# A change to a kernel

A Trainium2 kernel in Tile. Each change is traced through the code before it is run; then its result is given, and at the end why.

## The inputs

From the reference program:

~~~python
D_MODEL = 1024
BATCH = 1
SEQ = 2048
DEPTH = 2
HEAD_DIM = 64
ATTN_WIDTH = D_MODEL
N_Q_HEADS = ATTN_WIDTH // HEAD_DIM
N_KV_HEADS = N_Q_HEADS // 4
Q_PER_KV = N_Q_HEADS // N_KV_HEADS
KV_WIDTH = N_KV_HEADS * HEAD_DIM
WINDOW = 128
ATTN_BLOCK = 128
D_INNER = D_MODEL
SSM_HEAD_DIM = 64
N_SSM_HEADS = D_INNER // SSM_HEAD_DIM
N_SSM_GROUPS = 2
SSM_HEADS_PER_GROUP = N_SSM_HEADS // N_SSM_GROUPS
D_STATE = 128
CONV_WIDTH = 4
CHUNK = 128
CONV_CH = D_INNER + 2 * N_SSM_GROUPS * D_STATE
MIX_WIDTH = ATTN_WIDTH + D_INNER
IN_SPLITS = tuple(int(s) for s in np.cumsum([ATTN_WIDTH, KV_WIDTH, KV_WIDTH, ATTN_WIDTH, D_INNER, CONV_CH]))
IN_WIDTH = IN_SPLITS[-1] + N_SSM_HEADS
DEEPNORM_ALPHA = (2.0 * DEPTH) ** 0.25
DEEPNORM_BETA = (8.0 * DEPTH) ** -0.25
LN_EPS = 1e-5
RMS_EPS = 1e-5
kernel_name = "hybrid_swa_sink_ssd_deepnorm"
_drawn_inputs = setup_inputs
def setup_inputs(seed: int = 0) -> dict:
    key = jax.random.key(seed)
    ks = jax.random.split(key, 12)
    f32 = jnp.float32
    x = jax.random.normal(ks[0], (BATCH, SEQ, D_MODEL), f32)
    w_in = jax.random.normal(ks[1], (DEPTH, D_MODEL, IN_WIDTH), f32) * D_MODEL ** -0.5
    conv_w = jax.random.normal(ks[2], (DEPTH, CONV_WIDTH, CONV_CH), f32) * CONV_WIDTH ** -0.5
    conv_b = jax.random.normal(ks[3], (DEPTH, CONV_CH), f32) * 0.02
    dt0 = jnp.exp(jax.random.uniform(ks[4], (DEPTH, N_SSM_HEADS), f32) * (jnp.log(0.1) - jnp.log(0.001)) + jnp.log(0.001))
    dt_bias = dt0 + jnp.log(-jnp.expm1(-dt0))
    a_log = jnp.log(jax.random.uniform(ks[5], (DEPTH, N_SSM_HEADS), f32, 1.0, 16.0))
    d_skip = 1.0 + 0.1 * jax.random.normal(ks[6], (DEPTH, N_SSM_HEADS), f32)
    ssm_norm_w = 1.0 + 0.02 * jax.random.normal(ks[7], (DEPTH, D_INNER), f32)
    sinks = jax.random.normal(ks[8], (DEPTH, N_Q_HEADS), f32)
    w_out = jax.random.normal(ks[9], (DEPTH, MIX_WIDTH, D_MODEL), f32) * (MIX_WIDTH ** -0.5 * DEEPNORM_BETA)
    ln_g = 1.0 + 0.02 * jax.random.normal(ks[10], (DEPTH, D_MODEL), f32)
    ln_b = 0.02 * jax.random.normal(ks[11], (DEPTH, D_MODEL), f32)
    return {"x": x, "w_in": w_in, "conv_w": conv_w, "conv_b": conv_b, "dt_bias": dt_bias,
            "a_log": a_log, "d_skip": d_skip, "ssm_norm_w": ssm_norm_w, "sinks": sinks,
            "w_out": w_out, "ln_g": ln_g, "ln_b": ln_b}
def setup_inputs(seed=0):
    import zlib
    import numpy as np
    out = dict(_drawn_inputs(seed))
    spreads = {}
    factors = {'conv_b': 5.864, 'ssm_norm_w': 8.0, 'sinks': 67.087}
    for name, (base, spread) in spreads.items():
        noise = np.random.default_rng([zlib.crc32(name.encode()), seed]).standard_normal(out[name].shape)
        drawn = base * np.exp(spread * noise) if base else spread * noise
        out[name] = __import__('jax').numpy.asarray(drawn.astype(out[name].dtype))
    for name, factor in factors.items():
        out[name] = (out[name] * factor).astype(out[name].dtype)
    return out
~~~

## The kernel

This version passes the check below.

~~~python
from contextlib import ExitStack
import numpy as np
import concourse.bass as bass
import concourse.tile as tile
from concourse import mybir
from concourse.masks import make_identity
from concourse._compat import with_exitstack
F32 = mybir.dt.float32
F32R = mybir.dt.float32r
BF16 = mybir.dt.bfloat16
U8 = mybir.dt.uint8
AF = mybir.ActivationFunctionType
ALU = mybir.AluOpType
AX = mybir.AxisListType
P = 128
D = 1024
SEQ = 2048
DEPTH = 2
CH = 512
NCH = SEQ // CH
NB = CH // P
KT = D // P
ALPHA = (2.0 * DEPTH) ** 0.25
EPS = 1e-5
NEG = -1.0e30
WP = 512
GB = 1
@with_exitstack
def trunk(ctx, tc, a):
    nc = tc.nc
    PS = bass.MemoryType.PSUM
    const = ctx.enter_context(tc.tile_pool(name="const", bufs=1))
    lay = ctx.enter_context(tc.tile_pool(name="lay", bufs=2))
    xp = ctx.enter_context(tc.tile_pool(name="xp", bufs=1))
    wp = ctx.enter_context(tc.tile_pool(name="wp", bufs=3))
    ap_ = ctx.enter_context(tc.tile_pool(name="attn", bufs=2))
    sp = ctx.enter_context(tc.tile_pool(name="ssm", bufs=1))
    tp = ctx.enter_context(tc.tile_pool(name="tmp", bufs=2))
    sm = ctx.enter_context(tc.tile_pool(name="small", bufs=2))
    dram = ctx.enter_context(tc.tile_pool(name="dram", bufs=1, space=bass.MemoryType.DRAM))
    ps_acc = ctx.enter_context(tc.tile_pool(name="ps_acc", bufs=4, space=PS))
    ps_cm = ctx.enter_context(tc.tile_pool(name="ps_cm", bufs=2, space=PS))
    ps_mx = ctx.enter_context(tc.tile_pool(name="ps_mx", bufs=2, space=PS))
    def bank(pool, name):
        return pool.tile([P, 512], F32, name=name, tag="bank")
    h_dram = [dram.tile([CH, D], F32, name=f"h{c}") for c in range(NCH)]
    def w_load(src, n):
        t = wp.tile([P, WP], F32, name="wr")
        t = t[:, 0:n]
        nc.sync.dma_start(out=t if len(src.shape) == 2 else t.rearrange("p (k n) -> p k n", k=src.shape[1]), in_=src)
        return t
    ident = const.tile([P, P], F32, name="ident")
    make_identity(nc, ident)
    triu = const.tile([P, P], F32, name="triu")
    nc.sync.dma_start(out=triu, in_=a["triu"])
    triq = const.tile([P, P], F32, name="triq")
    nc.vector.tensor_scalar(out=triq, in0=triu, scalar1=0.25, scalar2=None, op0=ALU.mult)
    ones = const.tile([P, P], F32, name="ones")
    nc.vector.memset(ones, 1.0)
    low = const.tile([P, P], U8, name="low")
    nc.vector.tensor_copy(out=low, in_=w_load(a["low"], P))
    dh = const.tile([P, 16], F32, name="dh")
    nc.sync.dma_start(out=dh, in_=a["dh"])
    selc = const.tile([P, NB, P], F32R, name="selc")
    selc_f = w_load(a["selc"], 512)
    nc.vector.tensor_copy(out=selc, in_=selc_f.rearrange("p (c l) -> p c l", c=NB))
    zero = wp.tile([P, WP], F32, name="wr")[:, 0:192]
    nc.vector.memset(zero, 0.0)
    mhalf = const.tile([P, NB], F32, name="mhalf")
    nc.vector.memset(mhalf, -0.5)
    vw = []
    for i in range(3):
        pair = []
        for s in "hl":
            t = const.tile([P, 192], F32R, name=f"vw{s}{i}")
            nc.vector.tensor_copy(out=t, in_=zero)
            pair.append(t)
        vw.append(pair)
    kcar = [const.tile([P, 2, P], F32R, name=f"kc{i}") for i in range(4)]
    state = [const.tile([P, 512], F32, name=f"st{i}") for i in range(2)]
    halo = const.tile([P, 12, 3], F32, name="halo")
    cnt = {"w": 0, "vw": 0}
    def split(dst_h, dst_l, src, eng):
        if eng == "act":
            nc.scalar.copy(out=dst_h, in_=src)
        elif eng == "pool":
            nc.gpsimd.tensor_copy(out=dst_h, in_=src)
        else:
            nc.vector.tensor_copy(out=dst_h, in_=src)
        nc.vector.tensor_tensor(out=dst_l, in0=src, in1=dst_h.bitcast(F32), op=ALU.subtract)
    def w_split(dsrc, n, scale=None):
        src = w_load(dsrc, n)
        h = wp.tile([P, WP], F32R, name="wh")
        l = wp.tile([P, WP], F32R, name="wl")
        hs, ls = h[:, 0:n], l[:, 0:n]
        if scale is None:
            cnt["w"] += 1
            split(hs, ls, src, "act")
        else:
            nc.scalar.activation(out=hs, in_=src, func=AF.Copy, scale=scale)
            nc.vector.scalar_tensor_tensor(out=ls, in0=src, scalar=scale, in1=hs.bitcast(F32),
                                           op0=ALU.mult, op1=ALU.subtract)
        return hs, ls
    def layer_consts(L):
        c = {}
        t = lay.tile([P, 64], F32, name="rows")
        nc.sync.dma_start(out=t, in_=a["rows"][L])
        c["dtb"] = t[:, 0:16]
        c["aexp"] = lay.tile([P, 16], F32, name="aexp")
        nc.scalar.activation(out=c["aexp"], in_=t[:, 16:32], func=AF.Exp)
        c["dsk"] = lay.tile([P, 16], F32, name="dsk")
        nc.vector.tensor_scalar(out=c["dsk"], in0=t[:, 32:48], scalar1=0.5, scalar2=None, op0=ALU.mult)
        c["nsink"] = lay.tile([P, 16], F32, name="nsink")
        nc.vector.tensor_scalar(out=c["nsink"], in0=t[:, 48:64], scalar1=-1.0, scalar2=None, op0=ALU.mult)
        c["conv"] = lay.tile([P, 12, 5], F32, name="conv")
        nc.sync.dma_start(out=c["conv"], in_=a["conv"][L])
        c["nw"] = lay.tile([P, 8], F32, name="nw")
        nc.sync.dma_start(out=c["nw"], in_=a["nw"][L])
        return c
    def x_tiles():
        xh = [xp.tile([P, 4, CH], F32R, name=f"xh{i}") for i in range(2)]
        xl = [xp.tile([P, 4, CH], F32R, name=f"xl{i}") for i in range(2)]
        return xh, xl
    def stage_x(L, c):
        xh, xl = x_tiles()
        if L == 0:
            for k in range(KT):
                src = w_load(a["xT"][c][:, k, :], CH)
                split(xh[k // 4][:, k % 4, :], xl[k // 4][:, k % 4, :], src, "act")
        else:
            for b in range(NB):
                for kk in range(2):
                    r = w_load(h_dram[c][b * P:(b + 1) * P, kk * 512:(kk + 1) * 512], 512)
                    ps = bank(ps_mx, "ps_xt")
                    for k in range(4):
                        o = k * P
                        nc.tensor.transpose(out=ps[:, k * P:(k + 1) * P], in_=r[:, o:o + P], identity=ident)
                    pv = ps.rearrange("p (k t) -> p k t", k=4)
                    split(xh[kk][:, :, b * P:(b + 1) * P], xl[kk][:, :, b * P:(b + 1) * P], pv, "act")
        X = [(xh[k // 4][:, k % 4, :], xl[k // 4][:, k % 4, :]) for k in range(KT)]
        racc = []
        for b in range(NB):
            r = xp.tile([P, D], F32, name=f"racc{b}")
            src = a["xtok"][c * CH + b * P:c * CH + (b + 1) * P, :] if L == 0 else h_dram[c][b * P:(b + 1) * P, :]
            nc.sync.dma_start(out=r, in_=src)
            racc.append(r)
        return X, racc
    def proj_cm(X, wsrc, ps):
        for half in range(2):
            wh, wl = w_split(wsrc[:, half * 4:half * 4 + 4, :], 512)
            for kk in range(4):
                k = half * 4 + kk
                xh, xl = X[k]
                s = slice(kk * P, (kk + 1) * P)
                nc.tensor.matmul(out=ps, lhsT=wh[:, s], rhs=xh, start=(k == 0), stop=False)
                nc.tensor.matmul(out=ps, lhsT=wh[:, s], rhs=xl, start=False, stop=False)
                nc.tensor.matmul(out=ps, lhsT=wl[:, s], rhs=xh, start=False, stop=(k == KT - 1))
    def proj_tok(X, banks, k, wh, wl):
        for b in range(NB):
            xh, xl = X[k]
            s = slice(b * P, (b + 1) * P)
            nc.tensor.matmul(out=banks[b], lhsT=xh[:, s], rhs=wh, start=(k == 0), stop=False)
            nc.tensor.matmul(out=banks[b], lhsT=xh[:, s], rhs=wl, start=False, stop=False)
            nc.tensor.matmul(out=banks[b], lhsT=xl[:, s], rhs=wh, start=False, stop=(k == KT - 1))
    def stage_vdt(L, lc, X):
        banks = [bank(ps_acc, "ps_v") for _ in range(NB)]
        for k in range(KT):
            wh, wl = w_split(a["wvdt"][L][:, k, :], 272)
            proj_tok(X, [t[:, 0:272] for t in banks], k, wh, wl)
        vr = []
        dtr = sm.tile([P, NB, 16], F32, name="dtr", bufs=1)
        for b in range(NB):
            nc.vector.tensor_tensor(out=dtr[:, b, :], in0=banks[b][:, 256:272], in1=lc["dtb"], op=ALU.add)
            v = ap_.tile([P, 256], F32, name="vr", bufs=5)
            nc.scalar.copy(out=v, in_=banks[b][:, 0:256])
            vr.append(v)
        x = dtr.rearrange("p b h -> p (b h)")
        def t64(name):
            return sm.tile([P, 64], F32, name=name, bufs=1 if name[:2] in ("sp", "dt") and name not in ("dte", "dth") else 2)
        e, s, s2, q = t64("sp_e"), t64("sp_s"), t64("sp_s2"), t64("sp_q")
        nc.scalar.activation(out=e, in_=x, func=AF.Abs)
        nc.scalar.activation(out=e, in_=e, func=AF.Exp, scale=-1.0)
        nc.vector.tensor_scalar(out=s, in0=e, scalar1=2.0, scalar2=None, op0=ALU.add)
        nc.vector.reciprocal(out=s, in_=s)
        nc.vector.tensor_tensor(out=s, in0=s, in1=e, op=ALU.mult)
        nc.vector.tensor_tensor(out=s2, in0=s, in1=s, op=ALU.mult)
        nc.vector.tensor_scalar(out=q, in0=s2, scalar1=1.0 / 15, scalar2=None, op0=ALU.mult)
        for n in (13, 11, 9, 7, 5, 3):
            nc.vector.scalar_tensor_tensor(out=q, in0=q, scalar=1.0 / n, in1=s2, op0=ALU.add, op1=ALU.mult)
        nc.vector.scalar_tensor_tensor(out=q, in0=q, scalar=1.0, in1=s, op0=ALU.add, op1=ALU.mult)
        nc.vector.tensor_scalar(out=s, in0=x, scalar1=0.0, scalar2=None, op0=ALU.max)
        dt = t64("dt")
        nc.vector.scalar_tensor_tensor(out=dt, in0=q, scalar=2.0, in1=s, op0=ALU.mult, op1=ALU.add)
        da = sm.tile([P, 2, NB, 16], F32, name="da", bufs=1)
        nc.vector.scalar_tensor_tensor(out=da[:, 0], in0=dt.rearrange("p (b h) -> p b h", b=NB), scalar=-1.0,
                                       in1=lc["aexp"].unsqueeze(1).broadcast_to([P, NB, 16]),
                                       op0=ALU.mult, op1=ALU.mult)
        nc.vector.tensor_copy(out=da[:, 1], in_=da[:, 0])
        daf = da.rearrange("p u b h -> p (u b h)")
        ps = bank(ps_mx, "ps_da")
        nc.tensor.matmul(out=ps[:, 0:64], lhsT=triu, rhs=daf[:, 0:64], start=True, stop=True)
        nc.tensor.matmul(out=ps[:, 64:128], lhsT=ones, rhs=daf[:, 0:64], start=True, stop=True)
        nc.tensor.matmul(out=ps[:, 128:256], lhsT=daf, rhs=triu, start=True, stop=True)
        d = {}
        d["nacs"] = t64("nacs")
        nc.vector.tensor_scalar(out=d["nacs"], in0=ps[:, 0:64], scalar1=-1.0, scalar2=None, op0=ALU.mult)
        d["expA"] = t64("expA")
        nc.scalar.activation(out=d["expA"], in_=ps[:, 0:64], func=AF.Exp)
        nc.vector.tensor_scalar(out=d["expA"], in0=d["expA"], scalar1=0.5, scalar2=None, op0=ALU.mult)
        d["cdec"] = t64("cdec")
        nc.scalar.activation(out=d["cdec"], in_=ps[:, 64:128], func=AF.Exp)
        d["dte"] = t64("dte")
        nc.vector.tensor_tensor(out=d["dte"], in0=ps[:, 64:128], in1=d["nacs"], op=ALU.add)
        nc.scalar.activation(out=d["dte"], in_=d["dte"], func=AF.Exp)
        nc.vector.scalar_tensor_tensor(out=d["dte"], in0=d["dte"], scalar=0.25, in1=dt, op0=ALU.mult, op1=ALU.mult)
        d["dth"] = t64("dth")
        nc.vector.tensor_scalar(out=d["dth"], in0=dt, scalar1=0.5, scalar2=None, op0=ALU.mult)
        at = sm.tile([P, P], F32R, name="acsT")
        nc.vector.tensor_copy(out=at, in_=ps[:, 128:256])
        nc.vector.tensor_tensor(out=at[64:128], in0=ps[64:128, 128:256], in1=at.bitcast(F32)[64:128], op=ALU.subtract)
        d["acsT"] = at
        return vr, d
    def stage_k(L, c, pr, X):
        ps = bank(ps_cm, "ps_k")
        proj_cm(X, a["wcm"][L, pr], ps)
        kts = []
        for i in range(2):
            kv = 2 * pr + i
            kt = ap_.tile([P, 2, P + CH], F32R, name="kt", bufs=2)
            kf = kt.bitcast(F32)
            s, o = (slice(0, 64), slice(64, 128)) if i == 0 else (slice(64, 128), slice(0, 64))
            if c > 0:
                nc.gpsimd.tensor_copy(out=kt[:, :, 0:P], in_=kcar[kv].bitcast(F32))
            nc.scalar.copy(out=kt[s, 0, P:], in_=ps[s])
            nc.vector.tensor_tensor(out=kt[s, 1, P:], in0=ps[s], in1=kf[s, 0, P:], op=ALU.subtract)
            nc.scalar.copy(out=kt[o, 0, P:], in_=ps[s])
            nc.vector.tensor_copy(out=kt[o, 1, P:], in_=kf[s, 1, P:])
            nc.gpsimd.tensor_copy(out=kcar[kv], in_=kf[:, :, CH:CH + P])
            kts.append(kt)
        return kts
    def silu2(ps, name, pool, tag, bufs):
        th = tp.tile([P, 512], F32, name="th", bufs=1)
        nc.scalar.activation(out=th, in_=ps, func=AF.Tanh, scale=0.5)
        z = pool.tile([P, 512], F32, name=name, tag=tag, bufs=bufs)
        nc.vector.scalar_tensor_tensor(out=z, in0=th, scalar=1.0, in1=ps, op0=ALU.add, op1=ALU.mult)
        return z
    def proj_a(L, kv, X):
        qs, zs = [], []
        for j in range(2):
            ps = bank(ps_cm, "ps_q")
            proj_cm(X, a["wcm"][L, 2 + kv * 2 + j], ps)
            q = ap_.tile([P, 2, CH], F32R, name="q", bufs=3)
            qf = q.bitcast(F32)
            u, v = slice(0, 64), slice(64, 128)
            nc.scalar.activation(out=q[u, 0], in_=ps[u], func=AF.Copy, scale=0.125)
            nc.scalar.activation(out=q[v, 1], in_=ps[v], func=AF.Copy, scale=0.125)
            nc.vector.scalar_tensor_tensor(out=q[v, 0], in0=ps[u], scalar=0.125, in1=qf[u, 0],
                                           op0=ALU.mult, op1=ALU.subtract)
            nc.vector.scalar_tensor_tensor(out=q[u, 1], in0=ps[v], scalar=0.125, in1=qf[v, 1],
                                           op0=ALU.mult, op1=ALU.subtract)
            qs.append(q)
        for j in range(2):
            ps = bank(ps_cm, "ps_z")
            proj_cm(X, a["wcm"][L, 10 + kv * 2 + j], ps)
            zs.append(silu2(ps, "zsa", ap_, "zsa", 3))
        return qs, zs
    def v_window(v, kv):
        w = vw[cnt["vw"] % 3]
        cnt["vw"] += 1
        s = v[:, kv * 64:(kv + 1) * 64]
        nc.gpsimd.tensor_copy(out=w[0][:, 64:128], in_=s)
        nc.gpsimd.tensor_tensor(out=w[1][:, 64:128], in0=s, in1=w[0].bitcast(F32)[:, 64:128], op=ALU.subtract)
        return w
    def mix_a(L, lc, c, kv, vr, vprev, kt, qs, zs, mixt):
        bias = ap_.tile([P, 4, P], F32, name="bias", bufs=1)
        nc.sync.dma_start(out=bias, in_=a["bias"][kv])
        ns = lc["nsink"][:, kv * 4:kv * 4 + 4]
        wprev = v_window(vprev, kv) if c > 0 else None
        for b in range(NB):
            first = c == 0 and b == 0
            s4 = tp.tile([P, 4, P], F32, name="e4", bufs=3)
            if first:
                nc.gpsimd.memset(s4, NEG)
            blk = slice(b * P, (b + 1) * P)
            for j in range(2):
                ps = bank(ps_mx, "ps_s").rearrange("p (h u k) -> p h u k", h=2, u=2)
                for i in range(2):
                    if first:
                        ko, ks = ps[:, i, 1, :], slice(P, 2 * P)
                    else:
                        ko, ks = ps[:, i].rearrange("p u k -> p (u k)"), slice(b * P, b * P + 2 * P)
                    nc.tensor.matmul(out=ko, lhsT=qs[j][:, i, blk], rhs=kt[:, 0, ks], start=True, stop=False)
                    nc.tensor.matmul(out=ko, lhsT=qs[j][:, i, blk], rhs=kt[:, 1, ks], start=False, stop=True)
                sj = s4[:, 2 * j:2 * j + 2, :]
                if not first:
                    nc.scalar.copy(out=sj, in_=ps[:, :, 0, :])
                nc.vector.copy_predicated(out=sj, mask=low.unsqueeze(1).broadcast_to([P, 2, P]), data=ps[:, :, 1, :])
            m = sm.tile([P, 4], F32, name="m")
            for h in range(4):
                nc.vector.tensor_tensor_reduce(out=s4[:, h, :], in0=s4[:, h, :], in1=bias[:, h, :], scale=1.0,
                                               scalar=-3.0e38, op0=ALU.add, op1=ALU.max, accum_out=m[:, h:h + 1])
            nm = sm.tile([P, 4], F32, name="nm")
            nc.vector.scalar_tensor_tensor(out=nm, in0=m, scalar=-1.0, in1=ns, op0=ALU.mult, op1=ALU.min)
            es = sm.tile([P, 4], F32, name="es")
            nc.vector.tensor_tensor(out=es, in0=nm, in1=ns, op=ALU.subtract)
            nc.scalar.activation(out=es, in_=es, func=AF.Exp)
            den = sm.tile([P, 4], F32, name="den")
            for h in range(4):
                nc.scalar.activation(out=s4[:, h, :], in_=s4[:, h, :], func=AF.Exp, bias=nm[:, h:h + 1],
                                     accum_out=den[:, h:h + 1])
            nc.vector.tensor_tensor(out=den, in0=den, in1=es, op=ALU.add)
            nc.vector.reciprocal(out=den, in_=den)
            nc.vector.scalar_tensor_tensor(out=s4, in0=s4, scalar=0.5, in1=den.unsqueeze(2).broadcast_to([P, 4, P]),
                                           op0=ALU.mult, op1=ALU.mult)
            pt = bank(ps_mx, "ps_pt")
            for h in range(4):
                nc.tensor.transpose(out=pt[:, h * P:(h + 1) * P], in_=s4[:, h, :], identity=ident)
            ph = tp.tile([P, 4, P], F32R, name="fh")
            pl = tp.tile([P, 4, P], F32R, name="fl")
            split(ph, pl, pt.rearrange("p (h q) -> p h q", h=4), "act")
            wcur = v_window(vr[b], kv)
            terms = []
            if not first:
                gh = tp.tile([P, 4, P], F32R, name="gh", bufs=GB)
                gl = tp.tile([P, 4, P], F32R, name="gl", bufs=GB)
                for o, i in ((gh, ph), (gl, pl)):
                    nc.gpsimd.affine_select(out=o, in_=i.bitcast(F32), pattern=[[0, 4], [-1, P]],
                                            compare_op=ALU.is_ge, fill=0.0, base=-1, channel_multiplier=1)
                for i in (ph, pl):
                    nc.gpsimd.affine_select(out=i, in_=i.bitcast(F32), pattern=[[0, 4], [1, P]],
                                            compare_op=ALU.is_ge, fill=0.0, base=0, channel_multiplier=-1)
                terms += [(wprev[0], gh), (wprev[1], gh), (wprev[0], gl)]
            terms += [(wcur[0], ph), (wcur[1], ph), (wcur[0], pl)]
            po = bank(ps_mx, "ps_o")[:, 0:256].rearrange("p (j q) -> p j q", j=2)
            n = 0
            for w, pp in terms:
                for i in range(2):
                    nc.tensor.matmul(out=po, lhsT=w[:, 64 - 64 * i:192 - 64 * i],
                                     rhs=pp[:, i::2, :], start=(n == 0), stop=(n == 2 * len(terms) - 1))
                    n += 1
            t = tp.tile([P, 2, P], F32, name="yy")
            for j in range(2):
                nc.vector.tensor_tensor(out=t[:, j, :], in0=po[:, j, :], in1=zs[j][:, blk], op=ALU.mult)
            e0 = (kv % 2) * 2
            nc.scalar.copy(out=mixt[b][:, 0, e0:e0 + 2, :], in_=t)
            nc.vector.tensor_tensor(out=mixt[b][:, 1, e0:e0 + 2, :], in0=t,
                                    in1=mixt[b].bitcast(F32)[:, 0, e0:e0 + 2, :], op=ALU.subtract)
            wprev = wcur
    def new_mixt():
        return [xp.tile([P, 2, 4, P], F32R, name="mixt", bufs=4) for _ in range(NB)]
    def out_proj(L, grp, mixt, racc, evac, nw=None):
        for dh in range(2):
            banks = [bank(ps_acc, "ps_out") for _ in range(NB)]
            for e in range(4):
                wh, wl = w_split(a["wo"][L, grp, dh][:, e, :], 512, None if nw is None else nw[:, e:e + 1])
                for b in range(NB):
                    mh, ml = mixt[b][:, 0, e, :], mixt[b][:, 1, e, :]
                    nc.tensor.matmul(out=banks[b], lhsT=mh, rhs=wh, start=(e == 0), stop=False)
                    nc.tensor.matmul(out=banks[b], lhsT=mh, rhs=wl, start=False, stop=False)
                    nc.tensor.matmul(out=banks[b], lhsT=ml, rhs=wh, start=False, stop=(e == 3))
            for b in range(NB):
                evac(b, racc[b][:, dh * 512:(dh + 1) * 512], banks[b])
    def proj_s(L, lc, c, g, X, d):
        o = {}
        cl = {}
        xs_tok = sp.tile([P, NB, 512], F32, name="xs_tok")
        bt = [sp.tile([P, NB, P], F32R, name=f"bt{s}") for s in "hl"]
        for i in (4, 5, 0, 1, 2, 3):
            ti = g * 6 + i
            ps = bank(ps_cm, "ps_xbc")
            proj_cm(X, a["wcm"][L, 18 + ti], ps)
            raw = sp.tile([P, CH + 3], F32, name="craw", bufs=2)
            if c == 0:
                nc.gpsimd.memset(raw[:, 0:3], 0.0)
            else:
                nc.gpsimd.tensor_copy(out=raw[:, 0:3], in_=halo[:, ti, :])
            nc.scalar.copy(out=raw[:, 3:], in_=ps)
            nc.gpsimd.tensor_copy(out=halo[:, ti, :], in_=raw[:, CH:CH + 3])
            cw = lc["conv"][:, ti, :]
            acc = sp.tile([P, CH], F32, name="cacc", bufs=2)
            nc.scalar.activation(out=acc, in_=ps, func=AF.Identity, scale=cw[:, 3:4], bias=cw[:, 4:5])
            for j in range(3):
                nc.vector.scalar_tensor_tensor(out=acc, in0=raw[:, j:j + CH], scalar=cw[:, j:j + 1], in1=acc,
                                               op0=ALU.mult, op1=ALU.add)
            th = tp.tile([P, 512], F32, name="th", bufs=1)
            nc.scalar.activation(out=th, in_=acc, func=AF.Tanh, scale=0.5)
            nc.vector.scalar_tensor_tensor(out=acc, in0=th, scalar=1.0, in1=acc, op0=ALU.add, op1=ALU.mult)
            cl[i] = acc
            if i != 5:
                pt = bank(ps_mx, "ps_xt2")
                for b in range(NB):
                    nc.tensor.transpose(out=pt[:, b * P:(b + 1) * P], in_=acc[:, b * P:(b + 1) * P], identity=ident)
                pv = pt.rearrange("p (b n) -> p b n", b=NB)
                if i == 4:
                    split(bt[0], bt[1], pv, "act")
                else:
                    nc.scalar.copy(out=xs_tok[:, :, i * P:(i + 1) * P], in_=pv)
            else:
                ch_, cl_ = [sp.tile([P, CH], F32R, name=f"ct{s}") for s in "hl"]
                split(ch_, cl_, acc, "act")
                pc = bank(ps_mx, "ps_cb")
                for b in range(NB):
                    s = slice(b * P, (b + 1) * P)
                    nc.tensor.matmul(out=pc[:, s], lhsT=cl[4][:, s], rhs=acc[:, s], start=True, stop=True)
                cbm = sp.tile([P, NB, P], F32, name="cbm")
                nc.vector.tensor_tensor(out=cbm, in0=pc.rearrange("p (b l) -> p b l", b=NB),
                                        in1=triq.unsqueeze(1).broadcast_to([P, NB, P]), op=ALU.mult)
                o["cbm"] = cbm
                o["ct"] = (ch_, cl_)
        o["bt"] = bt
        o["xs"] = xs_tok
        banks = [bank(ps_acc, "ps_zs") for _ in range(NB)]
        for k in range(KT):
            wh, wl = w_split(a["wz"][L, g][:, k, :], 512)
            proj_tok(X, banks, k, wh, wl)
        o["zs"] = [silu2(banks[b], "zss", sp, "zss", 4) for b in range(NB)]
        return o
    def mix_s(L, lc, c, g, d, o, mixt):
        sel = [sp.tile([P, 4, P], F32R, name=f"sel{u}") for u in range(2)]
        for u in range(2):
            h0 = g * 8 + u * 4
            nc.gpsimd.tensor_tensor(out=sel[u], in0=d["acsT"].bitcast(F32).unsqueeze(1).broadcast_to([P, 4, P]),
                                    in1=dh[:, h0:h0 + 4].unsqueeze(2).broadcast_to([P, 4, P]), op=ALU.mult)
        ssq = sm.tile([P, NB], F32, name="ssq")
        for b in range(NB):
            blk = slice(b * P, (b + 1) * P)
            hs = slice(b * 16 + g * 8, b * 16 + g * 8 + 8)
            first = c == 0 and b == 0
            last = c == NCH - 1 and b == NB - 1
            xs = o["xs"][:, b, :].rearrange("p (h q) -> p h q", h=8)
            def bc(t):
                return t.unsqueeze(2).broadcast_to([P, 8, 64])
            xdt = tp.tile([P, 8, 64], F32, name="xx")
            nc.gpsimd.tensor_tensor(out=xdt, in0=xs, in1=bc(d["dth"][:, hs]), op=ALU.mult)
            yd = None
            es = []
            for u in range(2):
                pe = bank(ps_mx, "ps_e")
                nc.tensor.matmul(out=pe, lhsT=selc[:, b, :], rhs=sel[u], start=True, stop=True)
                e4 = tp.tile([P, 4, P], F32, name="e4", bufs=3)
                for h in range(4):
                    q = b * 16 + g * 8 + u * 4 + h
                    nc.vector.tensor_scalar(out=e4[:, h, :], in0=pe[:, h * P:(h + 1) * P],
                                            scalar1=d["nacs"][:, q:q + 1], scalar2=0.0, op0=ALU.add, op1=ALU.min)
                nc.scalar.activation(out=e4, in_=e4, func=AF.Exp)
                eng = nc.vector if u == 0 else nc.gpsimd
                eng.tensor_tensor(out=e4, in0=e4, in1=o["cbm"][:, b, :].unsqueeze(1).broadcast_to([P, 4, P]),
                                  op=ALU.mult)
                es.append(e4)
            yd = bank(ps_mx, "ps_yd")
            for h in range(8):
                nc.tensor.matmul(out=yd[:, h * 64:(h + 1) * 64], lhsT=es[h // 4][:, h % 4, :], rhs=xdt[:, h, :],
                                 start=True, stop=True)
            y = tp.tile([P, 512], F32, name="yy", bufs=2)
            yv = y.rearrange("p (h q) -> p h q", h=8)
            nc.gpsimd.tensor_tensor(out=yv, in0=xs, in1=bc(lc["dsk"][:, g * 8:g * 8 + 8]), op=ALU.mult)
            nc.vector.tensor_tensor(out=y, in0=y, in1=yd, op=ALU.add)
            if not first:
                sh = tp.tile([P, 512], F32R, name="gh", bufs=GB)
                sl = tp.tile([P, 512], F32R, name="gl", bufs=GB)
                split(sh, sl, state[g], "act")
                yo = bank(ps_mx, "ps_yo")
                ch_, cl_ = o["ct"]
                nc.tensor.matmul(out=yo, lhsT=ch_[:, blk], rhs=sh, start=True, stop=False)
                nc.tensor.matmul(out=yo, lhsT=ch_[:, blk], rhs=sl, start=False, stop=False)
                nc.tensor.matmul(out=yo, lhsT=cl_[:, blk], rhs=sh, start=False, stop=True)
                t1 = tp.tile([P, 8, 64], F32, name="xx")
                nc.vector.tensor_tensor(out=t1, in0=yo.rearrange("p (h q) -> p h q", h=8), in1=bc(d["expA"][:, hs]),
                                        op=ALU.mult)
                nc.gpsimd.tensor_tensor(out=yv, in0=yv, in1=t1, op=ALU.add)
            if not last:
                xd = tp.tile([P, 8, 64], F32, name="xx")
                nc.gpsimd.tensor_tensor(out=xd, in0=xs, in1=bc(d["dte"][:, hs]), op=ALU.mult)
                xh = tp.tile([P, 512], F32R, name="fh")
                xl = tp.tile([P, 512], F32R, name="fl")
                split(xh, xl, xd.rearrange("p h q -> p (h q)"), "act")
                stp = bank(ps_mx, "ps_st")
                bh, bl = o["bt"]
                nc.tensor.matmul(out=stp, lhsT=bh[:, b, :], rhs=xh, start=True, stop=False)
                nc.tensor.matmul(out=stp, lhsT=bh[:, b, :], rhs=xl, start=False, stop=False)
                nc.tensor.matmul(out=stp, lhsT=bl[:, b, :], rhs=xh, start=False, stop=True)
                sv = state[g].rearrange("p (h q) -> p h q", h=8)
                if first:
                    nc.vector.tensor_copy(out=state[g], in_=stp)
                else:
                    nc.gpsimd.tensor_tensor(out=sv, in0=sv, in1=bc(d["cdec"][:, hs]), op=ALU.mult)
                    nc.vector.tensor_tensor(out=state[g], in0=state[g], in1=stp, op=ALU.add)
            nc.gpsimd.tensor_tensor(out=y, in0=y, in1=o["zs"][b], op=ALU.mult)
            junk = tp.tile([P, 512], F32, name="th", bufs=1)
            nc.scalar.activation(out=junk, in_=y, func=AF.Square, accum_out=ssq[:, b:b + 1])
            pg = bank(ps_mx, "ps_g")
            for e in range(4):
                nc.tensor.transpose(out=pg[:, e * P:(e + 1) * P], in_=y[:, e * P:(e + 1) * P], identity=ident)
            split(mixt[b][:, 0], mixt[b][:, 1], pg.rearrange("p (e t) -> p e t", e=4), "act")
        rstd = sm.tile([P, NB], F32, name="rstd")
        nc.vector.tensor_scalar(out=rstd, in0=ssq, scalar1=1.0 / 2048, scalar2=EPS, op0=ALU.mult, op1=ALU.add)
        nc.gpsimd.tensor_tensor(out=rstd, in0=rstd, in1=mhalf, op=ALU.pow)
        nc.vector.tensor_scalar(out=rstd, in0=rstd, scalar1=0.5, scalar2=None, op0=ALU.mult)
        return rstd
    def norm_store(L, c, racc):
        for b in range(NB):
            r = racc[b]
            st = sm.tile([P, 2, 6], F32, name="bst")
            for i in range(2):
                nc.vector.bn_stats(out=st[:, i, :], in_=r[:, i * 512:(i + 1) * 512])
            mv = sm.tile([P, 2], F32, name="bmv")
            nc.vector.bn_aggr(out=mv, in_=st)
            rs = sm.tile([P, 1], F32, name="brs")
            nc.vector.tensor_scalar(out=rs, in0=mv[:, 1:2], scalar1=EPS, scalar2=None, op0=ALU.add)
            nc.gpsimd.tensor_tensor(out=rs, in0=rs, in1=mhalf[:, 0:1], op=ALU.pow)
            nc.vector.tensor_scalar(out=r, in0=r, scalar1=mv[:, 0:1], scalar2=rs, op0=ALU.subtract, op1=ALU.mult)
        for i in range(2):
            cs = slice(i * 512, (i + 1) * 512)
            gt = w_load(a["lng"][L][:, cs], 512)
            bt = w_load(a["lnb"][L][:, cs], 512)
            for b in range(NB):
                r = racc[b][:, cs]
                nc.gpsimd.tensor_tensor(out=r, in0=r, in1=gt, op=ALU.mult)
                nc.gpsimd.tensor_tensor(out=r, in0=r, in1=bt, op=ALU.add)
                if L == DEPTH - 1:
                    dst = a["out"][c * CH + b * P:c * CH + (b + 1) * P, cs]
                else:
                    dst = h_dram[c][b * P:(b + 1) * P, cs]
                nc.sync.dma_start(out=dst, in_=r)
    for L in range(DEPTH):
        lc = layer_consts(L)
        vprev = None
        for c in range(NCH):
            X, racc = stage_x(L, c)
            vr, d = stage_vdt(L, lc, X)
            for half in range(2):
                kts = stage_k(L, c, half, X)
                mixt = new_mixt()
                for i in range(2):
                    kv = half * 2 + i
                    qs, zs = proj_a(L, kv, X)
                    mix_a(L, lc, c, kv, vr, vprev, kts[i], qs, zs, mixt)
                def ev_a(b, r, ps, half=half):
                    if half == 0:
                        nc.vector.scalar_tensor_tensor(out=r, in0=r, scalar=ALPHA, in1=ps, op0=ALU.mult, op1=ALU.add)
                    else:
                        nc.vector.tensor_tensor(out=r, in0=r, in1=ps, op=ALU.add)
                out_proj(L, half, mixt, racc, ev_a)
                o = proj_s(L, lc, c, half, X, d)
                mixt = new_mixt()
                rstd = mix_s(L, lc, c, half, d, o, mixt)
                def ev_s(b, r, ps, rstd=rstd):
                    nc.vector.scalar_tensor_tensor(out=r, in0=ps, scalar=rstd[:, b:b + 1], in1=r,
                                                   op0=ALU.mult, op1=ALU.add)
                out_proj(L, 2 + half, mixt, racc, ev_s, lc["nw"][:, half * 4:half * 4 + 4])
            vprev = vr[NB - 1]
            norm_store(L, c, racc)
def _layout(x, w_in, conv_w, conv_b, dt_bias, a_log, d_skip, ssm_norm_w, sinks, w_out, ln_g, ln_b):
    f = np.float32
    x = np.asarray(x, f)[0]
    w_in = np.asarray(w_in, f)
    w_out = np.asarray(w_out, f)
    A = {}
    A["xT"] = x.T.reshape(KT, P, NCH, CH).transpose(2, 1, 0, 3)
    A["xtok"] = x
    cols = [1024 + 128 * i for i in range(2)] + [128 * i for i in range(8)] + [1536 + 128 * i for i in range(8)]
    for g in range(2):
        cols += [3584 + g * 512 + 128 * i for i in range(4)] + [4608 + g * 128, 4864 + g * 128]
    wk = w_in.reshape(DEPTH, KT, P, -1).transpose(0, 2, 1, 3)
    A["wcm"] = np.stack([wk[:, :, :, s:s + P] for s in cols], 1)
    A["wvdt"] = np.concatenate([wk[..., 1280:1536], wk[..., 5120:5136]], -1)
    A["wz"] = np.stack([wk[..., 2560 + g * 512:3072 + g * 512] for g in range(2)], 1)
    A["wo"] = w_out.reshape(DEPTH, 4, 4, P, 2, 512).transpose(0, 1, 4, 3, 2, 5)
    rows = np.concatenate([np.asarray(t, f) for t in (dt_bias, a_log, d_skip, sinks)], 1)
    A["rows"] = np.broadcast_to(rows[:, None, :], (DEPTH, P, 64))
    cv = np.concatenate([np.asarray(conv_w, f), np.asarray(conv_b, f)[:, None, :]], 1)
    order = []
    for g in range(2):
        order += [g * 512 + 128 * i for i in range(4)] + [1024 + g * 128, 1280 + g * 128]
    A["conv"] = np.stack([cv[:, :, s:s + P] for s in order], 1).transpose(0, 3, 1, 2)
    A["nw"] = np.asarray(ssm_norm_w, f).reshape(DEPTH, 8, P).transpose(0, 2, 1)
    A["lng"] = np.broadcast_to(np.asarray(ln_g, f)[:, None, :], (DEPTH, P, D))
    A["lnb"] = np.broadcast_to(np.asarray(ln_b, f)[:, None, :], (DEPTH, P, D))
    slopes = np.exp2(-8.0 * np.arange(1, 17, dtype=f) / 16).astype(f)
    i = np.arange(P)
    dist = ((i[:, None] - i[None, :]) % P).astype(f)
    A["bias"] = (-(slopes.reshape(4, 1, 4, 1) * dist[None, :, None, :])).astype(f)
    A["triu"] = (i[:, None] <= i[None, :]).astype(f)
    A["low"] = (i[None, :] <= i[:, None]).astype(f)
    r = np.arange(P)
    A["dh"] = (r[:, None] % 16 == np.arange(16)[None, :]).astype(f)
    A["selc"] = np.repeat(((r[:, None] % 64) // 16 == np.arange(4)[None, :]).astype(f), P, axis=1)
    return {k: np.ascontiguousarray(v) for k, v in A.items()}
def kernel(**inputs):
    import concourse.bacc as bacc
    from concourse.bass_utils import run_bass_kernel_spmd
    nc = bacc.Bacc("TRN2", target_bir_lowering=False, num_devices=1)
    arrays = _layout(**inputs)
    a = {n: nc.dram_tensor(n, v.shape, mybir.dt.from_np(v.dtype), kind="ExternalInput").ap()
         for n, v in arrays.items()}
    a["out"] = nc.dram_tensor("out", (SEQ, D), F32, kind="ExternalOutput").ap()
    with tile.TileContext(nc) as tc:
        trunk(tc, a)
    r = run_bass_kernel_spmd(nc, [arrays], core_ids=[0])
    return r.results[0]["out"].reshape(1, SEQ, D)
~~~

## The check

Each version is built for the chip and then run in the instruction-level simulator with its race detector on. The run must end, and the outputs must be finite and agree with the reference within bounds. A version can fail by a data race, a semaphore race, a deadlock, NaN or inf, wrong values, a read of memory that it has not written, or a refusal by the build. The simulator fills memory that was never written with NaN and refuses most reads of bytes that still belong to an earlier tile. Tile gives a tile its slot at its first write; tiles of one tag take their slots in the order in which the code first writes them, while other ready work may be reordered; a deadlock over slots is found when the kernel is built. The race detector takes semaphore waits and drains, with what follows from them, as order. Queue order serves between TensorE's matmuls and transposes, except in the row-tile case below; on another engine it does not order a compute instruction's write after an earlier compute instruction's read, whatever the distance. It also counts as data races, when nothing orders them, two engines on one PSUM bank and 32-partition quadrant, reads included; two matmuls from different row tiles of one tiling mode into one bank and quadrant; and two Pool instructions in which different Q7 cores both read or both write the same 16 partitions, the cores being counted from each operand's start partition. A wait on an engine's compute instruction covers its earlier compute instructions. Most reads of SBUF or PSUM bytes last written under another tensor's name are refused, padding included.

## Change 1, to the kernel above

~~~diff
--- before.py
+++ after.py
@@ -25,6 +25,8 @@
 NEG = -1.0e30
 WP = 512
 GB = 1
+CB = 4
+PJ = 3
 @with_exitstack
 def trunk(ctx, tc, a):
     nc = tc.nc
@@ -38,9 +40,9 @@
     tp = ctx.enter_context(tc.tile_pool(name="tmp", bufs=2))
     sm = ctx.enter_context(tc.tile_pool(name="small", bufs=2))
     dram = ctx.enter_context(tc.tile_pool(name="dram", bufs=1, space=bass.MemoryType.DRAM))
-    ps_acc = ctx.enter_context(tc.tile_pool(name="ps_acc", bufs=4, space=PS))
-    ps_cm = ctx.enter_context(tc.tile_pool(name="ps_cm", bufs=2, space=PS))
-    ps_mx = ctx.enter_context(tc.tile_pool(name="ps_mx", bufs=2, space=PS))
+    ps_pj = ctx.enter_context(tc.tile_pool(name="ps_pj", bufs=PJ, space=PS))
+    ps_mx = ctx.enter_context(tc.tile_pool(name="ps_mx", bufs=8 - PJ, space=PS))
+    ps_acc = ps_cm = ps_pj
     def bank(pool, name):
         return pool.tile([P, 512], F32, name=name, tag="bank")
     h_dram = [dram.tile([CH, D], F32, name=f"h{c}") for c in range(NCH)]
@@ -131,20 +133,22 @@
             for b in range(NB):
                 for kk in range(2):
                     r = w_load(h_dram[c][b * P:(b + 1) * P, kk * 512:(kk + 1) * 512], 512)
-                    ps = bank(ps_mx, "ps_xt")
+                    ps = bank(ps_pj, "ps_xt")
                     for k in range(4):
                         o = k * P
                         nc.tensor.transpose(out=ps[:, k * P:(k + 1) * P], in_=r[:, o:o + P], identity=ident)
                     pv = ps.rearrange("p (k t) -> p k t", k=4)
                     split(xh[kk][:, :, b * P:(b + 1) * P], xl[kk][:, :, b * P:(b + 1) * P], pv, "act")
         X = [(xh[k // 4][:, k % 4, :], xl[k // 4][:, k % 4, :]) for k in range(KT)]
+        return X
+    def load_res(L, c):
         racc = []
         for b in range(NB):
             r = xp.tile([P, D], F32, name=f"racc{b}")
             src = a["xtok"][c * CH + b * P:c * CH + (b + 1) * P, :] if L == 0 else h_dram[c][b * P:(b + 1) * P, :]
             nc.sync.dma_start(out=r, in_=src)
             racc.append(r)
-        return X, racc
+        return racc
     def proj_cm(X, wsrc, ps):
         for half in range(2):
             wh, wl = w_split(wsrc[:, half * 4:half * 4 + 4, :], 512)
@@ -369,25 +373,23 @@
             ti = g * 6 + i
             ps = bank(ps_cm, "ps_xbc")
             proj_cm(X, a["wcm"][L, 18 + ti], ps)
-            raw = sp.tile([P, CH + 3], F32, name="craw", bufs=2)
-            if c == 0:
-                nc.gpsimd.memset(raw[:, 0:3], 0.0)
-            else:
-                nc.gpsimd.tensor_copy(out=raw[:, 0:3], in_=halo[:, ti, :])
-            nc.scalar.copy(out=raw[:, 3:], in_=ps)
-            nc.gpsimd.tensor_copy(out=halo[:, ti, :], in_=raw[:, CH:CH + 3])
             cw = lc["conv"][:, ti, :]
-            acc = sp.tile([P, CH], F32, name="cacc", bufs=2)
+            acc = sp.tile([P, CH], F32, name="cacc", bufs=CB)
             nc.scalar.activation(out=acc, in_=ps, func=AF.Identity, scale=cw[:, 3:4], bias=cw[:, 4:5])
-            for j in range(3):
-                nc.vector.scalar_tensor_tensor(out=acc, in0=raw[:, j:j + CH], scalar=cw[:, j:j + 1], in1=acc,
-                                               op0=ALU.mult, op1=ALU.add)
+            for j in range(2, -1, -1):
+                m = 3 - j
+                nc.vector.scalar_tensor_tensor(out=acc[:, m:], in0=ps[:, 0:CH - m], scalar=cw[:, j:j + 1],
+                                               in1=acc[:, m:], op0=ALU.mult, op1=ALU.add)
+                if c > 0:
+                    nc.vector.scalar_tensor_tensor(out=acc[:, 0:m], in0=halo[:, ti, j:3], scalar=cw[:, j:j + 1],
+                                                   in1=acc[:, 0:m], op0=ALU.mult, op1=ALU.add)
+            nc.scalar.copy(out=halo[:, ti, :], in_=ps[:, CH - 3:CH])
             th = tp.tile([P, 512], F32, name="th", bufs=1)
             nc.scalar.activation(out=th, in_=acc, func=AF.Tanh, scale=0.5)
             nc.vector.scalar_tensor_tensor(out=acc, in0=th, scalar=1.0, in1=acc, op0=ALU.add, op1=ALU.mult)
             cl[i] = acc
             if i != 5:
-                pt = bank(ps_mx, "ps_xt2")
+                pt = bank(ps_pj, "ps_xt2")
                 for b in range(NB):
                     nc.tensor.transpose(out=pt[:, b * P:(b + 1) * P], in_=acc[:, b * P:(b + 1) * P], identity=ident)
                 pv = pt.rearrange("p (b n) -> p b n", b=NB)
@@ -398,7 +400,7 @@
             else:
                 ch_, cl_ = [sp.tile([P, CH], F32R, name=f"ct{s}") for s in "hl"]
                 split(ch_, cl_, acc, "act")
-                pc = bank(ps_mx, "ps_cb")
+                pc = bank(ps_pj, "ps_cb")
                 for b in range(NB):
                     s = slice(b * P, (b + 1) * P)
                     nc.tensor.matmul(out=pc[:, s], lhsT=cl[4][:, s], rhs=acc[:, s], start=True, stop=True)
@@ -522,34 +524,46 @@
                 else:
                     dst = h_dram[c][b * P:(b + 1) * P, cs]
                 nc.sync.dma_start(out=dst, in_=r)
+    def ev_alpha(b, r, ps):
+        nc.vector.scalar_tensor_tensor(out=r, in0=r, scalar=ALPHA, in1=ps, op0=ALU.mult, op1=ALU.add)
+    def ev_add(b, r, ps):
+        nc.vector.tensor_tensor(out=r, in0=r, in1=ps, op=ALU.add)
+    def ev_rstd(rstd):
+        def ev(b, r, ps):
+            nc.vector.scalar_tensor_tensor(out=r, in0=ps, scalar=rstd[:, b:b + 1], in1=r, op0=ALU.mult, op1=ALU.add)
+        return ev
+    late = []
+    def flush():
+        while late:
+            late.pop(0)()
     for L in range(DEPTH):
         lc = layer_consts(L)
         vprev = None
         for c in range(NCH):
-            X, racc = stage_x(L, c)
+            X = stage_x(L, c)
             vr, d = stage_vdt(L, lc, X)
             for half in range(2):
                 kts = stage_k(L, c, half, X)
+                qs, zs = proj_a(L, half * 2, X)
+                flush()
+                if half == 0:
+                    racc = load_res(L, c)
                 mixt = new_mixt()
-                for i in range(2):
-                    kv = half * 2 + i
-                    qs, zs = proj_a(L, kv, X)
-                    mix_a(L, lc, c, kv, vr, vprev, kts[i], qs, zs, mixt)
-                def ev_a(b, r, ps, half=half):
-                    if half == 0:
-                        nc.vector.scalar_tensor_tensor(out=r, in0=r, scalar=ALPHA, in1=ps, op0=ALU.mult, op1=ALU.add)
-                    else:
-                        nc.vector.tensor_tensor(out=r, in0=r, in1=ps, op=ALU.add)
-                out_proj(L, half, mixt, racc, ev_a)
+                mix_a(L, lc, c, half * 2, vr, vprev, kts[0], qs, zs, mixt)
+                qs, zs = proj_a(L, half * 2 + 1, X)
+                mix_a(L, lc, c, half * 2 + 1, vr, vprev, kts[1], qs, zs, mixt)
                 o = proj_s(L, lc, c, half, X, d)
+                out_proj(L, half, mixt, racc, ev_alpha if half == 0 else ev_add)
                 mixt = new_mixt()
                 rstd = mix_s(L, lc, c, half, d, o, mixt)
-                def ev_s(b, r, ps, rstd=rstd):
-                    nc.vector.scalar_tensor_tensor(out=r, in0=ps, scalar=rstd[:, b:b + 1], in1=r,
-                                                   op0=ALU.mult, op1=ALU.add)
-                out_proj(L, 2 + half, mixt, racc, ev_s, lc["nw"][:, half * 4:half * 4 + 4])
+                def tail(L=L, c=c, half=half, mixt=mixt, racc=racc, rstd=rstd, lc=lc):
+                    out_proj(L, 2 + half, mixt, racc, ev_rstd(rstd), lc["nw"][:, half * 4:half * 4 + 4])
+                    if half == 1:
+                        norm_store(L, c, racc)
+                late.append(tail)
             vprev = vr[NB - 1]
-            norm_store(L, c, racc)
+        if L == DEPTH - 1:
+            flush()
 def _layout(x, w_in, conv_w, conv_b, dt_bias, a_log, d_skip, ssm_norm_w, sinks, w_out, ln_g, ln_b):
     f = np.float32
     x = np.asarray(x, f)[0]
@@ -598,3 +612,4 @@
         trunk(tc, a)
     r = run_bass_kernel_spmd(nc, [arrays], core_ids=[0])
     return r.results[0]["out"].reshape(1, SEQ, D)
+TCKW={'schedule_with_timeline_sim':True}
~~~

### Trace

1. Inventory of the diff, in its order.
- Constants: `CB = 4`, `PJ = 3`.
- PSUM pools: `ps_acc` (4), `ps_cm` (2) and `ps_mx` (2) become `ps_pj` (`bufs=PJ`, 3) and `ps_mx` (`bufs=8 - PJ`, 5). `ps_acc = ps_cm = ps_pj` aliases the old names. Every tile still has tag `"bank"`.
- `stage_x`: `ps_xt` moves to `ps_pj`. The `racc` loads move into `load_res`.
- `proj_s`: `craw` is gone, the conv taps read `ps` and `halo` directly, the `halo` write moves to ScalarE, `cacc` gets 4 buffers, and `ps_xt2` and `ps_cb` move to `ps_pj`.
- Main loop: `proj_a` for the first kv precedes `flush()`, `load_res` follows it, the attention `out_proj` comes after `proj_s`, and the SSM `out_proj` and `norm_store` are deferred through `late`.
- `TCKW` is a module-level dictionary. No printed line reads it.

2. PSUM space. `bank` makes `[P, 512]` F32 tiles, 2 KiB per partition, one bank each. 3 + 5 = 8 banks, and the Trainium skill's PSUM page gives 8 per partition. The space fits exactly.

3. Slots of `ps_pj` against tiles live together, at L=0, c=0. `stage_x` takes its L == 0 branch and uses no PSUM, so the first user is `stage_vdt`: `banks = [bank(ps_acc, "ps_v") for _ in range(NB)]`, with NB = 512/128 = 4. That is four tiles of one tag in a pool of three slots. Do all four have to be live at once? The loop is `for k in range(KT): wh, wl = w_split(...); proj_tok(X, [...], k, wh, wl)`, and `proj_tok` runs b = 0..3 inside each k.
- k=0, b=0: first write of banks[0], slot 0, `start=True`.
- k=0, b=1: banks[1], slot 1.
- k=0, b=2: banks[2], slot 2.
- k=0, b=3: first write of banks[3]. No slot is free, so it must wait for the release of banks[0], [1] or [2].

banks[0] is released after its last accessors, `in0=banks[b][:, 256:272]` into `dtr` and `nc.scalar.copy(out=v, in_=banks[b][:, 0:256])`. Both read what the accumulation through k=7 writes (`stop=(k == KT - 1)`).

4. Can reordering rescue this, by letting the scheduler run k=1..7 of banks[0] before k=0 of banks[3]? Those matmuls need `wh` and `wl` for every k. In `w_split` these are `wp.tile([P, WP], F32R, name="wh")` and `name="wl"`, from `wp` with `bufs=3`.
- k=0 takes slot 0 of `wh`, k=1 slot 1, k=2 slot 2.
- k=3 needs a fourth `wh`, so it waits for the k=0 one.
- The k=0 `wh` is read by `matmul(out=banks[3], lhsT=xh[:, s], rhs=wh, start=True...)`, which is itself waiting for a PSUM slot.

The cycle is: banks[3] at k=0 waits for release of one of banks[0..2]; that release waits for its k=3 matmul; the k=3 matmul waits for `wh` of k=3; that waits for release of `wh` of k=0; and that waits for banks[3] at k=0. Even with the freest reordering of TensorE work, at most k=0, 1 and 2 of banks[0..2] can finish. In strict code order it stops sooner, at the b=3 matmul.

5. Could banks[3] avoid needing its own slot? The slices `t[:, 0:272]` are views of four separate `pool.tile` calls. Two 272-column F32 outputs would take 2176 bytes and not share a 2 KiB bank anyway. The alias `ps_acc = ps_cm = ps_pj` gives no extra slots, and the five slots of `ps_mx` belong to another pool. Before the change `ps_acc` had exactly 4 slots for exactly these 4 tiles. The cycle stands.

6. The same shape occurs elsewhere. `out_proj` holds 4 banks over e = 0..3 with 3 `wh` slots: e=3 needs the `wh` of e=0, held for banks[3]. The `ps_zs` loop in `proj_s` runs k = 0..7 with 4 banks. Both close the same cycle but come later.

7. Conv rewrite. Previously acc[t] took raw[t+j]·w[j], with raw[t+3] = ps[t]. For j=2, m=1: `acc[:, 1:]` reads `ps[:, 0:511]`, and acc[0] reads `halo[.., 2:3]`. For j=0, m=3: `acc[:, 3:]` reads `ps[:, 0:509]`, and acc[0..2] reads halo 0..2. These match. At c=0 the halo terms are zero and are skipped by `if c > 0`. The halo is written by `nc.scalar.copy(out=halo[:, ti, :], in_=ps[:, CH - 3:CH])` after those reads, and the tracked write-after-read orders it. VectorE has one PSUM tensor input, `ps`, with `acc` in SBUF, which the skill's PSUM page allows.

8. `cacc` and space. Dropping `craw` frees 2·515·4 = 4120 bytes (a little more with padding), and `cacc` adds 2·2048 = 4096. There is no net growth. `cl[4]` lives from i=4 to the `ps_cb` matmul at i=5, within 4 slots.

9. Deferred tail. `mixt` has 4 slots. The SSM `mixt` tiles are read by `tail`, and `flush()` stands before the next `new_mixt()`. `racc` is read by `norm_store` in that flush, before `load_res` rewrites it. `rstd` (2 slots) and `lc` (`lay`, bufs=2) outlive the tail. At L=1, c=0, `stage_x` reads `h_dram[0]`, whose store was issued at L=0, c=1; `h_dram[3]` is stored by the flush in L=1, c=0 and read only at c=3. The last chunk is flushed by `if L == DEPTH - 1: flush()`. The order is sound.

10. Weighing. The values, conv indices and deferred tail hold up. The deciding place is `stage_vdt` at L=0, c=0: four accumulators written round-robin under each k in a three-slot pool, with three weight slots that bar any reorder past k=2. It is certain on every schedule and arises while slots are assigned at build, before anything runs. The forecast is a slot deadlock reported by the build.

Verdict before the run: it deadlocks (chance of passing: 2 in 100).

### Result

The version deadlocked.

~~~text
DeadlockException: Deadlock detected!
Tile ps_v_186 (needed by I-202, InstMatmult from kernel.py::166) is waiting for a slot of tag 'bank' of pool 'ps_pj' (bufs=3); all of that tag's slots are held by ps_v_183, ps_v_184, ps_v_185.
Tile bias_1042 (needed by I-1043, InstDMACopy from kernel.py::280) is waiting for a slot of tag 'bias' (without tag= or offset=, a tile's tag is its name) of pool 'attn' (bufs=1); all of that tag's slots are held by bias_615.
Tile racc0_4868 (needed by I-4869, InstDMACopy from kernel.py::149) is waiting for a slot of tag 'racc0' (without tag= or offset=, a tile's tag is its name) of pool 'xp' (bufs=1); all of that tag's slots are held by racc0_603.
Tile racc1_4870 (needed by I-4871, InstDMACopy from kernel.py::149) is waiting for a slot of tag 'racc1' (without tag= or offset=, a tile's tag is its name) of pool 'xp' (bufs=1); all of that tag's slots are held by racc1_605.
Tile racc2_4872 (needed by I-4873, InstDMACopy from kernel.py::149) is waiting for a slot of tag 'racc2' (without tag= or offset=, a tile's tag is its name) of pool 'xp' (bufs=1); all of that tag's slots are held by racc2_607.
Tile racc3_4874 (needed by I-4875, InstDMACopy from kernel.py::149) is waiting for a slot of tag 'racc3' (without tag= or offset=, a tile's tag is its name) of pool 'xp' (bufs=1); all of that tag's slots are held by racc3_609.
Tile wh_243 (needed by I-245, InstTensorCopy from kernel.py::87) is waiting for a slot of tag 'wh' (without tag= or offset=, a tile's tag is its name) of pool 'wp' (bufs=3); all of that tag's slots are held by wh_189, wh_207, wh_225.
Tile wr_295 (needed by I-296, InstDMACopy from kernel.py::52) is waiting for a slot of tag 'wr' (without tag= or offset=, a tile's tag is its name) of pool 'wp' (bufs=3); all of that tag's slots are held by wr_241, wr_259, wr_277.
If the tiles on a line above must be live at the same time, raise bufs= for their tag or give some of them another tag.
[cut]
~~~

## Trying a fix

Steps 3 to 5 found this fault: `ps_v_186` is the fourth bank, while `ps_v_183` to `ps_v_185` fill `ps_pj` (bufs=3); `wh_243` waits behind `wh_189`, `wh_207`, `wh_225`. The printed message is cut. `PJ = 4` supplies the missing slot here and at the two loops of step 6.

~~~diff
--- before.py
+++ after.py
@@ -27,5 +27,5 @@
 GB = 1
 CB = 4
-PJ = 3
+PJ = 4
 @with_exitstack
 def trunk(ctx, tc, a):
~~~

Four slots hold the four accumulators of `ps_v`, `ps_zs` and `ps_out`, each set released before the next in code order. `8 - PJ` leaves `ps_mx` four banks, against two in the passing kernel, so PSUM still totals eight. The waits on `bias` and `racc` are for tiles whose uses all come earlier in code. The untested conv rewrite and deferred tail remain the risk; their indices and lifetimes agree, so a pass is likely. Chance of passing: 91 in 100.

The patched version passed the check.

The pass confirms that four slots let the build finish, and that the conv rewrite and deferred tail ran within bounds and without races in this check; no run tested either alone, and the patched version was not run on a chip. The patch cures the fault. It gives up one of the five banks that the change gave `ps_mx`. The same constant covers `ps_zs` and `ps_out`, so no other place needs mending.

## Why change 1 failed

The rule comes from the message's closing advice: tiles of one tag that must be live together need as many slots, or some of them need another tag. A buffer shared by all of them, such as one weight tile per `k`, keeps the ones that have slots from finishing early when it has fewer slots than the loop has steps, here three against eight. Before the change these lines were protected by `ps_acc`, a separate pool with `bufs=4`.

On a chip. The build stops while the instructions are being ordered, so no program exists and nothing reaches a chip.

The trace in hindsight. The forecast was right. Steps 3 and 4 decided it, and both hold: the message names the same shortage of accumulator slots and the same jam in the weight buffers.

The recounts hold: 2 · 272 · 4 = 2176, 2 · 515 · 4 = 4120, 2 · 2048 = 4096.

Step 6's further sites, `ps_out` and `ps_zs`, were never reached with three slots; the patched version gives them four. The conv rewrite of step 7 and the deferred tail of step 9 were not reached in the failing run either, since the build stopped first. The patched version keeps both unchanged and passed, which agrees with those steps.

To carry over. When PSUM pools are merged or resized, count for each tag the accumulators that one loop writes round-robin under each `k`, compare that with `bufs`, and check whether the weight buffers would let some of them finish early.
